# A change to a kernel

A Trainium2 kernel in raw Bass for eight cores. Each change is traced through the code before it is run; then its result is given, and at the end why.

## The inputs

From the reference program:

~~~python
D_MODEL = 1024
BATCH = 8
SEQ = 8192
DEPTH = 2
ATTN_WIDTH = D_MODEL // 2
HGRN_WIDTH = D_MODEL - ATTN_WIDTH
HEAD_DIM = 64
N_ATTN_HEADS = ATTN_WIDTH // HEAD_DIM
HGRN_EXPAND = 128
N_HGRN_HEADS = HGRN_WIDTH // HGRN_EXPAND
HGRN_HEAD_DIM = HGRN_WIDTH // N_HGRN_HEADS
DILATED_CONFIGS = ((128, 1), (512, 4), (2048, 16))
ATTN_BLOCK = 128
ROPE_THETA = 500000.0
ROPE_DIM = HEAD_DIM // 4
HGRN_CHUNK = 64
D_FF = 2816
FFN_RES_WEIGHT = 0.5
DEEPNORM_ALPHA = (2 * DEPTH) ** 0.25
DEEPNORM_BETA = (8 * DEPTH) ** -0.25
LN_EPS = 1e-5
RMS_EPS = 1e-6
N_SUBLAYERS = 3
IN_SPLITS = [int(s) for s in np.cumsum([ATTN_WIDTH] * 3 + [HGRN_WIDTH] * 3)]
IN_COLS = 3 * ATTN_WIDTH + 4 * HGRN_WIDTH
kernel_name = 'hybrid_dilated_attn_hgrn2_macaron'
def setup_inputs(seed: int = 0) -> dict:
    key = jax.random.key(seed)
    ks = jax.random.split(key, 16)
    nrm = jax.random.normal
    x = nrm(ks[0], (BATCH, SEQ, D_MODEL), jnp.float32)
    c = nrm(ks[1], (BATCH, D_MODEL), jnp.float32)
    positions = jnp.broadcast_to(jnp.arange(SEQ, dtype=jnp.int32)[None, :], (BATCH, SEQ))
    ln_g = 1.0 + 0.02 * nrm(ks[2], (DEPTH, N_SUBLAYERS, D_MODEL), jnp.float32)
    ln_b = 0.02 * nrm(ks[3], (DEPTH, N_SUBLAYERS, D_MODEL), jnp.float32)
    ada_w = nrm(ks[4], (DEPTH, D_MODEL, N_SUBLAYERS * 3 * D_MODEL), jnp.float32) * (0.1 * D_MODEL ** -0.5)
    ada_b = 0.02 * nrm(ks[5], (DEPTH, N_SUBLAYERS * 3 * D_MODEL), jnp.float32)
    ffn1_w_in = nrm(ks[6], (DEPTH, D_MODEL, 2 * D_FF), jnp.float32) * D_MODEL ** -0.5
    ffn1_w_out = nrm(ks[7], (DEPTH, D_FF, D_MODEL), jnp.float32) * (D_FF ** -0.5 * DEEPNORM_BETA)
    ffn2_w_in = nrm(ks[8], (DEPTH, D_MODEL, 2 * D_FF), jnp.float32) * D_MODEL ** -0.5
    ffn2_w_out = nrm(ks[9], (DEPTH, D_FF, D_MODEL), jnp.float32) * (D_FF ** -0.5 * DEEPNORM_BETA)
    mix_w_in = nrm(ks[10], (DEPTH, D_MODEL, IN_COLS), jnp.float32) * D_MODEL ** -0.5
    mix_w_out = nrm(ks[11], (DEPTH, D_MODEL, D_MODEL), jnp.float32) * (D_MODEL ** -0.5 * DEEPNORM_BETA)
    hgrn_norm_w = 1.0 + 0.02 * nrm(ks[12], (DEPTH, HGRN_WIDTH), jnp.float32)
    hgrn_lb_logits = 0.5 * nrm(ks[13], (DEPTH, HGRN_WIDTH), jnp.float32)
    return {'x': x, 'c': c, 'positions': positions, 'ln_g': ln_g, 'ln_b': ln_b,
            'ada_w': ada_w, 'ada_b': ada_b,
            'ffn1_w_in': ffn1_w_in, 'ffn1_w_out': ffn1_w_out,
            'ffn2_w_in': ffn2_w_in, 'ffn2_w_out': ffn2_w_out,
            'mix_w_in': mix_w_in, 'mix_w_out': mix_w_out,
            'hgrn_norm_w': hgrn_norm_w, 'hgrn_lb_logits': hgrn_lb_logits}
~~~

## The kernel

This version passes the check below. Parts that the changes do not touch are left out, as marked.

~~~python
import math
from contextlib import ExitStack
import numpy as np
import concourse.bass as bass
import concourse.mybir as mybir
from concourse.bass_utils import run_bass_kernel_spmd
F32 = mybir.dt.float32
BF16 = mybir.dt.bfloat16
I32 = mybir.dt.int32
AF = mybir.ActivationFunctionType
ALU = mybir.AluOpType
D = 1024
NCH = 8
# ... lines 14 to 18 left out
LN_EPS = 1e-5
# ... lines 20 to 33 left out
class Tracker:
    def __init__(self, nc, es):
        self.nc = nc
        self.es = es
# ... lines 38 to 41 left out
        for n in self.engs:
            self.sems[n] = es.enter_context(nc.semaphore("s_" + n))
# ... lines 44 to 70 left out
    def op(self, en, deps, inst_fn):
        if en == "pool" and self.pool_serial:
            self.wait(en, self.last(en))
        self.wait(en, deps)
        inst = inst_fn(self.engs[en])
        self.cnt[en] += 1
        inst.then_inc(self.sems[en], 1)
        return ("e_" + en, self.sems[en], self.cnt[en])
    def last(self, en):
# ... lines 80 to 82 left out
    def dma(self, en, deps, dname, out, in_):
        self.wait(en, deps)
        d = self.dsem(dname, en == "pool")
        self.engs[en].dma_start(out=out, in_=in_).then_inc(d[0], 16)
        d[1] += 16
        return self.dtok(dname)
# ... lines 89 to 92 left out
    def barrier(self):
        toks = self.all_tokens()
        for en in self.engs:
            self.wait(en, toks)
        self.alias = {}
class Buf:
    def __init__(self, t):
        self.t = t
        self.w = {}
        self.r = {}
# ... lines 103 to 120 left out
def opb(tr, en, reads, writes, fn, deps=None):
    tok = tr.op(en, _deps(reads, writes, deps, en), fn)
    _mark(tok, reads, writes)
    return tok
def dmab(tr, en, dname, reads, writes, out, in_, deps=None):
    tok = tr.dma(en, _deps(reads, writes, deps), dname, out, in_)
    _mark(tok, reads, writes)
    return tok
# ... lines 129 to 147 left out
class Builder:
    def __init__(self, S, layers=DEPTH, debug_outs=(), stop_after=None):
        self.S = S
        self.layers = layers
        self.debug_outs = debug_outs
        self.stop_after = stop_after
    def sb(self, es, name, shape, dt):
        self.uid = getattr(self, "uid", 0) + 1
        return es.enter_context(self.nc.sbuf_tensor("sb%d_%s" % (self.uid, name), shape, dt))
    def ps(self, es, name, shape, dt=F32):
        self.uid = getattr(self, "uid", 0) + 1
        return es.enter_context(self.nc.psum_tensor("ps%d_%s" % (self.uid, name), shape, dt))
    def build(self):
        S = self.S
# ... lines 162 to 164 left out
        self.x_in = dt_("x", [S, D], F32, kind="ExternalInput").ap()
# ... lines 166 to 179 left out
        self.xT = [scratch("xT0", [D, S], F32), scratch("xT1", [D, S], F32)]
# ... lines 181 to 183 left out
        self.lnr = scratch("lnr", [2, S], F32)
        self.cosT = scratch("cosT", [128, S], F32)
        self.sinT = scratch("sinT", [128, S], F32)
        with ExitStack() as es:
# ... lines 188 to 190 left out
            self.tr.barrier()
        return nc
    def setup(self, es):
        nc, tr = self.nc, self.tr
        self.ident_f = self.sb(es, "ident_f", [128, 128], F32)
        self.ident_b = self.sb(es, "ident_b", [128, 128], BF16)
        self.ones_b = self.sb(es, "ones_b", [128, 128], BF16)
# ... lines 198 to 211 left out
        es0 = ExitStack()
        cst = self.sb(es0, "cst", [128, NCST], F32)
        t0 = tr.dma("sp", None, "setup_c", cst[:], self.consts_in)
        tok = tr.op("dve", t0, lambda e: e.tensor_copy(out=self.ident_f[:], in_=cst[:, 0:128]))
# ... lines 216 to 220 left out
        tok1 = tr.op("pool", None, lambda e: e.memset(self.ones_b[:], 1.0))
        tok2 = tr.op("pool", None, lambda e: e.memset(self.epst[:, 0:1], LN_EPS / (ALPHA * ALPHA)))
# ... lines 223 to 225 left out
        self.const_tok = [tokc, tok1, tok3, tok4, t0]
        with ExitStack() as es2:
            vraw = self.sb(es2, "vraw", [128, 3, 128], F32)
            pst = self.ps(es2, "pst", [128, 512], F32)
            psa = self.ps(es2, "psa", [128, 512], F32)
# ... lines 231 to 234 left out
            for i in range(3):
                toks.append(tr.dma("sp", None, "setup_v%d" % i, vraw[0:nrow[i], i, :],
                                   self.vecs_in[i * 128:i * 128 + nrow[i], :]))
            tp = None
            for i in range(3):
                tp = tr.op("pe", [toks[i], tok], lambda e: e.transpose(
# ... lines 241 to 246 stand in the diff
                tl = tr.dma("sp", free[cb % 2], "adaw%d" % (cb % 2), buf[:],
                            self.ada_w[0, :, cb * 1024:(cb + 1) * 1024].rearrange("(c p) n -> p c n", p=128))
                tm = None
                for j in range(8):
                    col = cb * 8 + j
                    for kc in range(8):
                        tm = tr.op("pe", [tl, tc], lambda e: e.matmul(
                            psa[:, col:col + 1], lhsT=buf[:, kc, j * 128:(j + 1) * 128], rhs=cond[:, kc:kc + 1],
                            start=(kc == 0), stop=(kc == 7)))
                free[cb % 2] = tm
# ... lines 257 to 263 stand in the diff
                out=self.lbv[:, 4:8], in0=self.vecs[:, V_LB + 4:V_LB + 8], in1=self.vecs[:, V_LB:V_LB + 4], op=ALU.subtract))
            t3 = tr.op("act", t2, lambda e: e.activation(out=self.lbv[:, 4:8], in_=self.lbv[:, 4:8], func=AF.Sigmoid))
            t4 = tr.op("dve", t3, lambda e: e.tensor_scalar(
                out=self.oml[:], in0=self.lbv[:], scalar1=-1.0, scalar2=1.0, op0=ALU.mult, op1=ALU.add))
# ... lines 268 to 273 left out
            tr.barrier()
        es0.close()
    def mod_cols(self, l, sub, g, dep):
        tr = self.tr
        base = l * 72 + sub * 24 + g * 8
# ... lines 279 to 283 left out
        rw = 1.0 if sub == 1 else 0.5
        return tr.op("dve", dep, lambda e: e.tensor_scalar(
            out=o, in0=i, scalar1=1.0, scalar2=rw / ALPHA, op0=ALU.add, op1=ALU.mult))
    def rest_cols(self, dep):
        tok = None
        for l in range(DEPTH):
            for sub in range(3):
                for g in range(3):
                    if l * 72 + sub * 24 + g * 8 >= 40:
                        tok = self.mod_cols(l, sub, g, dep)
        self.combine(tok)
    def combine(self, tlast):
        tr = self.tr
        for l in range(DEPTH):
# ... lines 298 to 301 left out
            ta = tr.op("dve", tlast, lambda e: e.tensor_tensor(
                out=self.cmb[:, d0:d0 + 8], in0=self.vecs[:, g0:g0 + 8], in1=self.msc[:, m0 + 8:m0 + 16], op=ALU.mult))
            tb = tr.op("dve", tlast, lambda e: e.tensor_tensor(
                out=self.cmb[:, d0 + 8:d0 + 16], in0=self.vecs[:, b0:b0 + 8], in1=self.msc[:, m0 + 8:m0 + 16], op=ALU.mult))
            tr.op("dve", [ta, tb], lambda e: e.tensor_tensor(
                out=self.cmb[:, d0 + 8:d0 + 16], in0=self.cmb[:, d0 + 8:d0 + 16], in1=self.msc[:, m0:m0 + 8], op=ALU.add))
    def dump(self, name, ap, shape, dt=F32):
        if not self.debug_outs:
            return
        d = self.nc.dram_tensor("dbg_" + name, list(shape), dt, kind="ExternalOutput").ap()
        self.tr.dma("sp", self.tr.all_tokens(), "dbg", d, ap)
# ... lines 313 to 319 stand in the diff
            cur = 1 - cur
            if self.stop_after == ("ffn", l, 0):
                break
            self.attn(l)
            if self.stop_after == ("attn", l):
                break
            self.mixer_out(l, self.xT[cur], self.xT[1 - cur])
# ... lines 327 to 369 stand in the diff
            xin = [self.sb(es, "to_x%d" % i, [128, NCH, 512], F32) for i in range(2)]
            xo = [self.sb(es, "to_o%d" % i, [128, 4, D], F32) for i in range(2)]
            pss = [self.ps(es, "to_p%d" % i, [128, 512], F32) for i in range(4)]
            ps_free = [None] * 4
            xin_free = [None] * 2
            xo_free = [None] * 2
            nb = 0
            for it in range(S // 512):
                b = it % 2
                tl = tr.dma("sp", xin_free[b], "to_l%d" % b, xin[b][:],
                            src[:, it * 512:(it + 1) * 512].rearrange("(c p) t -> p c t", p=128))
                evs = []
                for j in range(4):
                    for h in range(2):
                        pb = nb % 4
                        nb += 1
                        tp = None
                        for cc in range(4):
                            c = h * 4 + cc
                            tp = tr.op("pe", [tl, ps_free[pb], self.const_tok], lambda e: e.transpose(
                                pss[pb][:, cc * 128:(cc + 1) * 128], xin[b][:, c, j * 128:(j + 1) * 128], self.ident_f[:]))
                        if (j + h) % 2 == 0:
                            te = tr.op("act", [tp, xo_free[b]], lambda e: e.copy(
                                out=xo[b][:, j, h * 512:(h + 1) * 512], in_=pss[pb][:]))
                        else:
                            te = tr.op("dve", [tp, xo_free[b]], lambda e: e.tensor_copy(
                                out=xo[b][:, j, h * 512:(h + 1) * 512], in_=pss[pb][:]))
                        ps_free[pb] = te
                        evs.append(te)
                xin_free[b] = tp
                ts = tr.dma("pool", evs, "to_s%d" % b,
                            self.out[it * 512:(it + 1) * 512, :].rearrange("(j p) d -> p j d", p=128), xo[b][:])
                xo_free[b] = ts
            tr.barrier()
    def rope_setup(self):
        nc, tr, S = self.nc, self.tr, self.S
        CW = min(2048, S)
        PI = math.pi
        with ExitStack() as es:
            posi = Buf(self.sb(es, "r_pi", [128, CW], I32))
            ang = Buf(self.sb(es, "r_ang", [128, CW], F32))
            m1 = Buf(self.sb(es, "r_m1", [128, CW], F32))
            m2 = Buf(self.sb(es, "r_m2", [128, CW], F32))
            cK = Buf(None)
            cK.w = {t[0]: t for t in self.const_tok}
            invf = self.ccol[:, 0:1]
            halfpi = self.ccol[:, 1:2]
            for i in range(S // CW):
                a, b = i * CW, (i + 1) * CW
                dmab(tr, "act", "r_l", [], [posi], posi.t[:], self.pos_in[0:1, a:b].partition_broadcast(128))
                opb(tr, "dve", [posi], [ang], lambda e: e.tensor_copy(out=ang.t[:], in_=posi.t[:]))
                opb(tr, "dve", [cK], [ang], lambda e: e.tensor_scalar(
                    out=ang.t[:], in0=ang.t[:], scalar1=invf, scalar2=None, op0=ALU.mult))
                C1 = 6.28125
                C2 = 2 * PI - C1
                opb(tr, "dve", [ang], [m1], lambda e: e.tensor_scalar(
                    out=m1.t[:], in0=ang.t[:], scalar1=1.0 / (2 * PI), scalar2=None, op0=ALU.mult))
                opb(tr, "dve", [m1], [posi], lambda e: e.tensor_copy(out=posi.t[:], in_=m1.t[:]))
                opb(tr, "dve", [posi], [m1], lambda e: e.tensor_copy(out=m1.t[:], in_=posi.t[:]))
                opb(tr, "dve", [m1], [ang], lambda e: e.scalar_tensor_tensor(
                    out=ang.t[:], in0=m1.t[:], scalar=-C1, in1=ang.t[:], op0=ALU.mult, op1=ALU.add))
                opb(tr, "dve", [m1], [ang], lambda e: e.scalar_tensor_tensor(
                    out=ang.t[:], in0=m1.t[:], scalar=-C2, in1=ang.t[:], op0=ALU.mult, op1=ALU.add))
                opb(tr, "dve", [], [ang], lambda e: e.tensor_scalar(
                    out=ang.t[:], in0=ang.t[:], scalar1=-PI, scalar2=PI, op0=ALU.max, op1=ALU.min))
                opb(tr, "dve", [ang], [m2], lambda e: e.scalar_tensor_tensor(
                    out=m2.t[:], in0=ang.t[:], scalar=-1.0, in1=ang.t[:], op0=ALU.mult, op1=ALU.max))
                opb(tr, "act", [ang], [m1], lambda e: e.activation(out=m1.t[:], in_=ang.t[:], func=AF.Sin))
                opb(tr, "act", [cK], [m2], lambda e: e.activation(out=m2.t[:], in_=m2.t[:], func=AF.Sin, bias=halfpi, scale=-1.0))
                dmab(tr, "act", "r_s1", [m1], [], self.sinT[:, a:b], m1.t[:])
                dmab(tr, "act", "r_s2", [m2], [], self.cosT[:, a:b], m2.t[:])
    def attn(self, l):
        nc, tr, S = self.nc, self.tr, self.S
        NSEG = S // 2048
        NIT = NSEG * 4
        tr.pool_serial = True
        with ExitStack() as es:
            B = lambda name, shape, dt: Buf(self.sb(es, name, shape, dt))
            P = lambda name, shape, dt=F32: Buf(self.ps(es, name, shape, dt))
            cK = Buf(None)
# ... lines 450 to 453 left out
            ht = [B("a_ht%d" % i, [128, NCH, 512], BF16) for i in range(4)]
# ... lines 455 to 471 left out
            pss = [P("a_ps%d" % i, [128, 2, 512]) for i in range(2)]
# ... lines 473 to 494 left out
            def pre(n):
                s_, jl = divmod(n, 4)
# ... lines 497 to 515 left out
                for g in range(2):
# ... lines 517 to 523 left out
                    t1, sh, dest = t1b[g], shb[g], rot[g][s_ % 2]
# ... lines 525 to 539 left out
            def projQK(i_):
                s_, c = divmod(i_, 4)
# ... lines 542 to 565 left out
                for g in range(2):
                    rb = rot[g][s_ % 2]
                    for hh in range(2):
                        src = rb.t[c * 32 + hh * 16:c * 32 + hh * 16 + 16, :]
# ... lines 570 to 586 left out
            def vview(i_):
                s_, c = divmod(i_, 4)
                cc = slice(c * 256, (c + 1) * 256)
                return s_, cc
            def ld16(i_, k):
                s_, cc = vview(i_)
# ... lines 593 to 598 left out
            def ld4(i_, T):
                s_, cc = vview(i_)
# ... lines 601 to 608 left out
            def ld1(i_, T):
                s_, cc = vview(i_)
# ... lines 611 to 621 left out
            NU = len(units)
            def unit_fns(i_):
                s_, c = divmod(i_, 4)
# ... lines 625 to 627 left out
                def kblk(o, b):
                    src = kc_
                    if o == 2:
                        if b < 0:
                            src, b = kp_, b + 16
                        return src, src and src.t[:].rearrange("p (m r) -> p r m", r=16)[:, b, :]
                    if o == 1:
                        T, r = b
                        if T < 0:
                            src, T = kp_, 3
                        return src, src and src.t[:].rearrange("p (t m r) -> p t r m", t=4, r=4)[:, T, r, :]
                    if b < 0:
                        src, b = kp_, 15
# ... lines 641 to 651 left out
                def scores(o, blks):
                    ps = pss[nxt("ps", 2)]
                    has = []
                    for x, b in enumerate(blks):
                        for cp in range(2):
                            src, kap = kblk(o, b if cp == 0 else prev(o, b))
# ... lines 658 to 741 left out
            def phaseB():
# ... lines 743 to 748 left out
                for i_ in range(NIT):
                    s_, c = divmod(i_, 4)
# ... lines 751 to 817 left out
            for i_ in range(NIT):
                ga, na = (phaseA(i_ + 1), 16 + (12 if i_ + 5 < NIT else 0)) if i_ + 1 < NIT else (None, 0)
                done, nb = 0, 2 * NU
# ... lines 821 to 831 left out
            tr.barrier()
        tr.pool_serial = False
    def mixer_out(self, l, src, dst):
        nc, tr, S = self.nc, self.tr, self.S
        T = 512
        NT = S // T
# ... lines 838 to 843 left out
        with ExitStack() as es:
            B = lambda name, shape, dt: Buf(self.sb(es, name, shape, dt))
            P = lambda name, shape, dt=F32: Buf(self.ps(es, name, shape, dt))
            cK = Buf(None)
            cK.w = {t[0]: t for t in self.const_tok + self.lb_tok + self.setup_tok}
            wh = [B("h_w%d" % i, [128, NCH, 512], BF16) for i in range(4)]
            wo = [B("h_wo%d" % i, [128, 2, D], BF16) for i in range(4)]
            ht = [B("h_ht%d" % i, [128, NCH, T], BF16) for i in range(2)]
# ... lines 852 to 858 left out
            SG = [[B("h_SG%d%d" % (h, i), [128, T], BF16) for i in range(2)] for h in range(4)]
# ... lines 860 to 867 left out
            ob = [Buf(ob_t) for _ in range(4)]
# ... lines 869 to 872 left out
            xt = [[B("h_x%d%d" % (i, c), [128, T], F32) for c in range(NCH)] for i in range(2)]
            zb = [B("h_zb%d" % i, [128, T], BF16) for i in range(2)]
            zq = [B("h_zq%d" % i, [128, T], BF16) for i in range(2)]
            mean = B("h_mean", [128, T], F32)
            rstd = B("h_rstd", [128, T], F32)
            msq = rstd
            tri1 = B("h_tri", [64, 4, 128], BF16)
            tri2 = B("h_tri2", [128, 4, 64], BF16)
            rmask = B("h_rm", [128, T], BF16)
            pp = [P("h_pp%d" % i, [128, 512]) for i in range(2)]
# ... lines 883 to 890 stand in the diff
                cnt[k] = v + 1
                return v % n
            for g in (2, 1, 0, 3):
                for hf in range(2):
                    dmab(tr, "pool", "h_w%d%d" % (g, hf), [], [Buf(None)], wh[g].t[:, 4 * hf:4 * hf + 4, :],
# ... lines 896 to 898 left out
            for i in (2, 3, 0, 1):
                dmab(tr, "pool", "h_wo%d" % i, [], [wo[i]], wo[i].t[:],
                     self.w_mix_out[l, i * 256:(i + 1) * 256, :].rearrange("(m p) d -> p m d", p=128))
            opb(tr, "dve", [], [tri1], lambda e: e.memset(tri1.t[:], 1.0))
            for h in range(4):
                opb(tr, "dve", [cK], [tri1], lambda e: e.tensor_copy(out=tri1.t[:, h, 0:64], in_=self.tri[0:64, 0:64]))
                opb(tr, "dve", [cK], [tri2], lambda e: e.tensor_copy(out=tri2.t[64:128, h, :], in_=self.tri[64:128, 64:128]))
# ... lines 906 to 910 left out
            def load_h(j):
                if j < NT:
                    b = j % 2
                    dmab(tr, "sp", "h_lh%d" % b, [], [ht[b]], ht[b].t[:],
                         self.hT[:, j * T:(j + 1) * T].rearrange("(k p) t -> p k t", p=128))
            def load_a(j):
                if j < NT:
                    b = j % 2
                    dmab(tr, "sp", "h_la%d" % b, [], [ma[b]], ma[b].t[:],
                         self.mixT[0:512, j * T:(j + 1) * T].rearrange("(k p) t -> p k t", p=128))
            def load_x(j):
                if j < NT:
                    b = j % 2
                    for q in range(2):
                        dsts = xt[b][4 * q:4 * q + 4]
                        for c in range(4):
                            dmab(tr, "sp", "h_lx%d%d%d" % (b, q, c), [], [dsts[c]], dsts[c].t[:],
                                 src[(4 * q + c) * 128:(4 * q + c + 1) * 128, j * T:(j + 1) * T])
            def proj(j, g, h):
                pq = pp[nxt("pp", 2)]
                hb = ht[j % 2]
                for kc in range(NCH):
                    opb(tr, "pe", [wh[g], hb], [pq], lambda e: e.matmul(
                        pq.t[:], lhsT=wh[g].t[:, kc, h * 128:(h + 1) * 128], rhs=hb.t[:, kc, :],
                        start=(kc == 0), stop=(kc == NCH - 1)))
# ... lines 936 to 939 left out
            def a_qg(j, i):
                h, w = divmod(i, 2)
                dst = SG[h][j % 2] if w else qs[h]
# ... lines 943 to 989 left out
            def b_A(ch):
# ... lines 991 to 1003 left out
                opb(tr, "dve", [psA, tri2], [am], lambda e: e.tensor_tensor(
                    out=a4[64:128, :, 64:128], in0=p4[64:128, :, 64:128], in1=tri2.t[64:128, :, :], op=ALU.mult))
                return am
            def b_U(j, ch):
                x = ex[j % 2]
                opb(tr, "dve", [W, x], [U], lambda e: e.tensor_tensor(
                    out=U.t[:].rearrange("p (h n) -> p h n", h=4), in0=W.t[:].rearrange("p (h n) -> p h n", h=4),
                    in1=x.t[:, :, 2 * ch:2 * ch + 1].to_broadcast([128, 4, 128]), op=ALU.mult))
                sb = STb[nxt("stb", 2)]
                opb(tr, "act", [U], [sb], lambda e: e.copy(out=sb.t[:], in_=U.t[:]))
                return sb
            def b_PS(j, ch):
# ... lines 1016 to 1022 left out
                opb(tr, "dve", [x], [W], lambda e: e.tensor_tensor(
                    out=W.t[:].rearrange("p (h n) -> p h n", h=4), in0=W.t[:].rearrange("p (h n) -> p h n", h=4),
                    in1=x.t[:, :, 2 * ch + 1:2 * ch + 2].to_broadcast([128, 4, 128]), op=ALU.mult))
            def b_O(j, ch, am, sb):
                c0 = ch * 128
                vb = VV[ch][j % 2]
                for h in range(4):
                    hs = slice(h * 128, (h + 1) * 128)
# ... lines 1031 to 1036 left out
            def b_sq(h):
                opb(tr, "act", [ob[h]], [osq[h % 2]], lambda e: e.activation(
                    out=osq[h % 2].t[:], in_=ob_t[:, h, :], func=AF.Square))
            def b_rms(j, h):
                pq = psA if h % 2 == 0 else psO
                r = rt[h % 2]
                opb(tr, "pe", [osq[h % 2], cK], [pq], lambda e: e.matmul(
                    pq.t[:], lhsT=self.ones_h[:], rhs=osq[h % 2].t[:], start=True, stop=True))
                opb(tr, "act", [pq, cK], [r], lambda e: e.activation(
                    out=r.t[:], in_=pq.t[:], func=AF.Ln, bias=self.epsc(RMS_EPS), scale=1.0))
                opb(tr, "act", [], [r], lambda e: e.activation(out=r.t[:], in_=r.t[:], func=AF.Exp, scale=-0.5))
                opb(tr, "pool", [r], [ob[h]], lambda e: e.tensor_tensor(
                    out=ob_t[:, h, :], in0=ob_t[:, h, :], in1=r.t[:], op=ALU.mult))
            def b_go(j, h):
                g = mg[j % 2]
                opb(tr, "dve", [ob[h], SG[h][j % 2], cK], [g], lambda e: e.scalar_tensor_tensor(
# ... lines 1053 to 1058 stand in the diff
                    opb(tr, "pe", [wo[m // 2], s_], [psy], lambda e: e.matmul(
                        psy.t[:], lhsT=wo[m // 2].t[:, m % 2, dc * 128:(dc + 1) * 128], rhs=s_.t[:, m % 4, :],
                        start=(i == 0), stop=(i == 7)))
                opb(tr, "dve", [psy, cK], [x], lambda e: e.scalar_tensor_tensor(
                    out=x.t[:], in0=psy.t[:], scalar=gf(dc), in1=x.t[:], op0=ALU.mult, op1=ALU.add))
                z, q = zb[dc % 2], zq[dc % 2]
                opb(tr, "act", [x], [z], lambda e: e.copy(out=z.t[:], in_=x.t[:]))
                opb(tr, "pool", [x], [q], lambda e: e.tensor_tensor(out=q.t[:], in0=x.t[:], in1=x.t[:], op=ALU.mult))
            def c_st(j, dc):
# ... lines 1068 to 1086 stand in the diff
            load_a(0)
            load_x(1)
            load_a(1)
            C1 = {8: 0, 10: 1, 12: 2, 14: 3, 16: 4, 18: 5}
            C2 = {0: 6, 2: 7}
            BS = {7: 0, 10: 1, 13: 2, 16: 3}
            ok = lambda j: 0 <= j < NT
            for p in range(-1, NT + 2):
                am = None
                for s in range(20):
# ... lines 1097 to 1129 left out
                    if ok(p + 1):
                        if s < 4:
                            a_v(p + 1, s)
                        elif s < 8:
                            a_f(p + 1, s - 4)
                        elif s < 16:
# ... lines 1136 to 1145 left out
                            a_exp(2 * s - 36)
                            a_exp(2 * s - 35)
                    if ok(p - 1):
                        if s in C1:
                            c_mm(p - 1, C1[s])
# ... lines 1151 to 1157 stand in the diff
        which = 0 if sub == 0 else 1
        base = l * 72 + sub * 24
        sh = lambda c: self.msc[:, base + c:base + c + 1]
        sc = lambda c: self.msc[:, base + 8 + c:base + 9 + c]
        gf = lambda c: self.msc[:, base + 16 + c:base + 17 + c]
        nb_ = l * 72 + (sub + 1) * 24
        sh2 = lambda c: self.msc[:, nb_ + c:nb_ + c + 1]
        sc2 = lambda c: self.msc[:, nb_ + 8 + c:nb_ + 9 + c]
        gcol = lambda c: self.vecs[:, V_LNG + (l * 3 + sub) * 8 + c:V_LNG + (l * 3 + sub) * 8 + c + 1]
        bcol = lambda c: self.vecs[:, V_LNB + (l * 3 + sub) * 8 + c:V_LNB + (l * 3 + sub) * 8 + c + 1]
        pg_ = lambda c: self.vecs[:, V_LNG + (l * 3 + 1) * 8 + c:V_LNG + (l * 3 + 1) * 8 + c + 1]
        pb_ = lambda c: self.vecs[:, V_LNB + (l * 3 + 1) * 8 + c:V_LNB + (l * 3 + 1) * 8 + c + 1]
        with ExitStack() as es:
            B = lambda name, shape, dt: Buf(self.sb(es, name, shape, dt))
            P = lambda name, shape, dt=F32: Buf(self.ps(es, name, shape, dt))
            cK = Buf(None)
            cK.w = {t[0]: t for t in self.const_tok + self.setup_tok}
            w_in = self.sb(es, "w_in", [128, NCH, 2 * DFF], BF16)
            w_out = self.sb(es, "w_out", [128, NHC, D], BF16)
            wA = [Buf(w_in) for _ in range(NHC // 2)]
            wB = [Buf(w_out) for _ in range(NHC // 2)]
            ht = [B("f_h%d" % c, [128, T], BF16) for c in range(NCH)]
            hid = [B("f_hid%d" % m, [128, T], BF16) for m in range(NHC)]
            z = [B("f_z%d" % c, [128, T], F32) for c in range(NCH)]
            NXC = 2 if sub == 2 or l + sub == 0 else 3
            xc = [B("f_xc%d" % i, [128, T], F32) for i in range(NXC)]
# ... lines 1184 to 1187 left out
            zsb = B("f_zsb", [128, T], BF16)
            qsb = B("f_qsb", [128, T], BF16)
            mean, rstd = zs, qs
            pren = sub == 2
            mi = [B("f_mi%d" % i, [128, T], F32) for i in range(2)] if pren else None
# ... lines 1193 to 1198 stand in the diff
            pg = [P("f_pg%d" % i, [128, 512]) for i in range(2)]
            pu = [P("f_pu%d" % i, [128, 512]) for i in range(2)]
            py = [P("f_py%d" % i, [128, 512]) for i in range(2)]
            pst = [P("f_ps%d" % i, [128, 512]) for i in range(2)]
            cnt = {}
# ... lines 1204 to 1207 left out
            def rload(t):
                if pren:
                    for i, b in enumerate((mi[t % 2], ri[t % 2])):
                        dmab(tr, "sp", "f_lr%d%d" % (t % 2, i), [], [b], b.t[:],
                             self.lnr[i:i + 1, t * T:(t + 1) * T].partition_broadcast(128))
            def norm(t, b):
                opb(tr, "pool", [mi[t % 2]], [b], lambda e: e.tensor_tensor(
                    out=b.t[:], in0=b.t[:], in1=mi[t % 2].t[:], op=ALU.subtract))
                opb(tr, "dve", [ri[t % 2]], [b], lambda e: e.tensor_tensor(
                    out=b.t[:], in0=b.t[:], in1=ri[t % 2].t[:], op=ALU.mult))
# ... lines 1218 to 1223 stand in the diff
                if pren:
                    norm(t, b)
                    s_, o_ = self.cmb[:, l * 16 + c:l * 16 + c + 1], self.cmb[:, l * 16 + 8 + c:l * 16 + 9 + c]
                opb(tr, "act", [b, cK], [ht[c]], lambda e: e.activation(
                    out=ht[c].t[:], in_=b.t[:], func=AF.Identity, bias=o_, scale=s_))
            def znorm(t, c):
                norm(t, z[c])
                opb(tr, "act", [cK], [z[c]], lambda e: e.activation(
# ... lines 1232 to 1238 stand in the diff
                    for half, pb in ((0, pg[i]), (1, pu[i])):
                        col0 = half * DFF + m * 128
                        for c in range(NCH):
                            opb(tr, "pe", [ht[c], wA[m // 2]], [pb], lambda e: e.matmul(
                                pb.t[:], lhsT=w_in[:, c, col0:col0 + 128], rhs=ht[c].t[:],
                                start=(c == 0), stop=(c == NCH - 1)))
                    s = sg[nxt("sg", 2)]
                    opb(tr, "act", [pg[i]], [s], lambda e: e.activation(out=s.t[:], in_=pg[i].t[:], func=AF.Silu))
                    opb(tr, "dve", [s, pu[i]], [hid[m]], lambda e: e.tensor_tensor(
                        out=hid[m].t[:], in0=s.t[:], in1=pu[i].t[:], op=ALU.mult))
                    yield
            NB = DEPTH * 72 - 40
            PER = 7
            def aload(i):
                if i < 2 * NB:
                    lb, cb = divmod(40 + i // 2, 72)
                    b = aw[i % 2]
                    dmab(tr, "sp", "f_law%d" % (i % 2), [], [b], b.t[:],
                         self.ada_w[lb, (i % 2) * 512:(i % 2 + 1) * 512, cb * 128:(cb + 1) * 128].rearrange("(c p) n -> p c n", p=128))
            def astep(i, t):
                k = i // 2
                a, b = ac[k % 2], aw[i % 2]
                for c in range(4):
                    kc = (i % 2) * 4 + c
                    cn = self.cond[:, kc:kc + 1]
                    if kc == 0:
                        opb(tr, "dve", [b, cK], [a], lambda e: e.tensor_scalar(
                            out=a.t[:], in0=b.t[:, c, :], scalar1=cn, scalar2=None, op0=ALU.mult))
                    else:
                        opb(tr, "dve", [b, cK], [a], lambda e: e.scalar_tensor_tensor(
                            out=a.t[:], in0=b.t[:, c, :], scalar=cn, in1=a.t[:], op0=ALU.mult, op1=ALU.add))
                aload(i + 2)
            def asum(k, t):
                a, o = ac[k % 2], k - t * PER
                opb(tr, "pe", [a, cK], [py[0]], lambda e: e.matmul(
                    py[0].t[:, o:o + 1], lhsT=a.t[:], rhs=self.ones_f[:], start=True, stop=True))
# ... lines 1275 to 1280 stand in the diff
                    if m >= 3 and i < 2 * n1:
                        astep(i, t)
                    if m == 20 and n1 > n0:
                        opb(tr, "dve", [py[0], cK], [adaB], lambda e: e.tensor_tensor(
                            out=self.ada[:, 40 + n0:40 + n1], in0=py[0].t[:, 0:n1 - n0],
                            in1=self.vecs[:, V_ADAB + 40 + n0:V_ADAB + 40 + n1], op=ALU.add))
                    yield
# ... lines 1288 to 1294 stand in the diff
                                xload(t + 1, c)
                        for c in (2 * dc, 2 * dc + 1):
                            hmake(t + 1, c)
                            if c + NXC < NCH:
                                xload(t + 1, c + NXC)
                    pb = py[dc % 2]
                    for m in range(NHC):
                        opb(tr, "pe", [hid[m], wB[m // 2]], [pb], lambda e: e.matmul(
                            pb.t[:], lhsT=w_out[:, m, dc * 128:(dc + 1) * 128], rhs=hid[m].t[:],
                            start=(m == 0), stop=(m == NHC - 1)))
                    zc = z[dc]
                    opb(tr, "dve", [pb, cK], [zc], lambda e: e.scalar_tensor_tensor(
                        out=zc.t[:], in0=pb.t[:], scalar=gf(dc), in1=zc.t[:], op0=ALU.mult, op1=ALU.add))
                    q = qs if dc == 0 else zqt
                    opb(tr, "act", [zc], [q], lambda e: e.activation(out=q.t[:], in_=zc.t[:], func=AF.Square))
                    if dc > 0:
# ... lines 1311 to 1316 stand in the diff
                yield
                yield
                for b, p_ in ((zsb, pst[0]), (qsb, pst[1])):
                    opb(tr, "pe", [b, cK], [p_], lambda e: e.matmul(p_.t[:], lhsT=self.ones_b[:], rhs=b.t[:], start=True, stop=True))
                opb(tr, "act", [pst[0]], [mean], lambda e: e.activation(out=mean.t[:], in_=pst[0].t[:], func=AF.Copy, scale=1.0 / D))
                opb(tr, "act", [pst[0]], [rstd], lambda e: e.activation(out=rstd.t[:], in_=pst[0].t[:], func=AF.Square, scale=1.0 / D))
                opb(tr, "dve", [pst[1]], [rstd], lambda e: e.scalar_tensor_tensor(
                    out=rstd.t[:], in0=pst[1].t[:], scalar=1.0 / D, in1=rstd.t[:], op0=ALU.mult, op1=ALU.subtract))
                yield
                opb(tr, "act", [cK], [rstd], lambda e: e.activation(
                    out=rstd.t[:], in_=rstd.t[:], func=AF.Ln, bias=self.epsc(LN_EPS), scale=1.0))
                opb(tr, "act", [], [rstd], lambda e: e.activation(out=rstd.t[:], in_=rstd.t[:], func=AF.Exp, scale=-0.5))
                yield
                for dc in range(NCH):
                    eng = "dve" if dc % 2 == 0 else "pool"
                    zc = z[dc]
                    opb(tr, eng, [mean], [zc], lambda e: e.tensor_tensor(out=zc.t[:], in0=zc.t[:], in1=mean.t[:], op=ALU.subtract))
# ... lines 1334 to 1339 stand in the diff
                        opb(tr, "act", [zc, cK], [h], lambda e: e.activation(
# ... lines 1341 to 1346 stand in the diff
                        yield
                        yield
# ... lines 1349 to 1356 stand in the diff
                    b = wA[m0 // 2]
                    tok = tr.dma("pool", None, "w_a%d_%d" % (m0 // 2, half), w_in[:, :, c0:c0 + 256],
                                 self.w_ffn_in[which][l, :, c0:c0 + 256].rearrange("(c p) n -> p c n", p=128))
                    b.w[tok[0]] = tok
            for m0 in range(0, NHC, 2):
# ... lines 1362 to 1367 stand in the diff
                    for r_, op_ in ((mi[0], ALU.subtract), (ri[0], ALU.mult)):
                        opb(tr, "dve", [r_], [z[c]], lambda e: e.tensor_tensor(
                            out=z[c].t[:], in0=z[c].t[:], in1=r_.t[:], op=op_))
                opb(tr, "act", [z[c], cK], [ht[c]], lambda e: e.activation(
                    out=ht[c].t[:], in_=z[c].t[:], func=AF.Identity, bias=o_, scale=s_))
            def zfirst():
                for c in range(NCH):
                    opb(tr, "act", [cK], [z[c]], lambda e: e.activation(
                        out=z[c].t[:], in_=z[c].t[:], func=AF.Identity, bias=pb_(c), scale=pg_(c)))
                    yield
                for i in range(16):
                    yield
            pending = zfirst() if pren else None
            if bg:
                aload(0)
                aload(1)
            for t in range(NT):
                g1 = background(mm1(t), t) if bg else mm1(t)
# ... lines 1386 to 1388 left out
            for _ in pending:
                pass
            if bg:
                assert NT * PER >= NB or S < 8192
                for t in range(NT, -(-NB // PER)):
                    for _ in background(iter(range(NHC)), t):
                        pass
                self.rest_cols(list(adaB.w.values()))
            tr.barrier()
# ... lines 1398 to 1439 left out
def kernel(**inputs):
    S = 8192
# ... lines 1442 to 1445 left out
~~~

## The check

Each version is built for the chip and then run in the instruction-level simulator with its race detector on. The run must end, and the outputs must be finite and agree with the reference within bounds. A version can fail by a data race, a semaphore race, a deadlock, NaN or inf, wrong values, a read of memory that it has not written, or a refusal by the build. The simulator fills memory that was never written with NaN and refuses most reads of bytes that still belong to an earlier tile.

## Change 1, to the kernel above

~~~diff
--- before.py
+++ after.py
@@ -241,6 +241,7 @@
                     pst[:, i * 128:i * 128 + nrow[i]], vraw[0:nrow[i], i, :], self.ident_f[0:nrow[i], 0:nrow[i]]))
             tv = tr.op("dve", tp, lambda e: e.tensor_copy(out=self.vecs[:], in_=pst[:, 0:NVEC]))
             tc = tr.op("act", tv, lambda e: e.activation(out=cond[:], in_=self.vecs[:, V_C:V_C + 8], func=AF.Silu))
+            self.rope_setup()
             free = [None, None]
             for cb in range(5):
                 buf = wbuf[cb % 2]
@@ -257,7 +258,6 @@
             ta = tr.op("dve", [tm, tv], lambda e: e.tensor_tensor(
                 out=self.ada[:, 0:40], in0=psa[:, 0:40], in1=self.vecs[:, V_ADAB:V_ADAB + 40], op=ALU.add))
             toks = [self.mod_cols(0, 0, g, ta) for g in range(3)] + [self.mod_cols(0, 1, g, ta) for g in range(2)]
-            self.rope_setup()
             self.setup_tok = toks + [tv, tof]
             t1 = tr.op("pool", [tv], lambda e: e.memset(self.lbv[:], 0.0))
             t2 = tr.op("dve", [t1, tv], lambda e: e.tensor_tensor(
@@ -313,7 +313,6 @@
     def epsc(self, eps):
         return self.epst[:, 0:1] if eps > 2e-6 else self.epst[:, 1:2]
     def run_phases(self):
-        self.transpose_in()
         cur = 0
         for l in range(self.layers):
             self.ffn(l, 0, self.xT[cur], self.xT[1 - cur], hdst=self.hT)
@@ -327,43 +326,12 @@
             cur = 1 - cur
             if self.stop_after == ("mix", l):
                 break
-            self.ffn(l, 2, self.xT[cur], self.xT[1 - cur])
+            last = l == self.layers - 1
+            self.ffn(l, 2, self.xT[cur], self.xT[1 - cur], final=last)
             cur = 1 - cur
+            if last:
+                return
         self.transpose_out(self.xT[cur])
-    def transpose_in(self):
-        nc, tr, S = self.nc, self.tr, self.S
-        with ExitStack() as es:
-            xin = [self.sb(es, "ti_x%d" % i, [128, 4, D], F32) for i in range(2)]
-            xo = [self.sb(es, "ti_o%d" % i, [128, NCH, 512], F32) for i in range(2)]
-            pss = [self.ps(es, "ti_p%d" % i, [128, 512], F32) for i in range(4)]
-            ps_free = [None] * 4
-            xin_free = [None] * 2
-            xo_free = [None] * 2
-            nb = 0
-            for it in range(S // 512):
-                b = it % 2
-                tl = tr.dma("sp", xin_free[b], "ti_l%d" % b, xin[b][:],
-                            self.x_in[it * 512:(it + 1) * 512, :].rearrange("(j p) d -> p j d", p=128))
-                evs = []
-                for c in range(NCH):
-                    pb = nb % 4
-                    nb += 1
-                    tp = None
-                    for j in range(4):
-                        tp = tr.op("pe", [tl, ps_free[pb], self.const_tok], lambda e: e.transpose(
-                            pss[pb][:, j * 128:(j + 1) * 128], xin[b][:, j, c * 128:(c + 1) * 128], self.ident_f[:]))
-                    eng = "act" if c % 2 == 0 else "dve"
-                    if eng == "act":
-                        te = tr.op("act", [tp, xo_free[b]], lambda e: e.copy(out=xo[b][:, c, :], in_=pss[pb][:]))
-                    else:
-                        te = tr.op("dve", [tp, xo_free[b]], lambda e: e.tensor_copy(out=xo[b][:, c, :], in_=pss[pb][:]))
-                    ps_free[pb] = te
-                    evs.append(te)
-                xin_free[b] = tp
-                ts = tr.dma("pool", evs, "ti_s%d" % b,
-                            self.xT[0][:, it * 512:(it + 1) * 512].rearrange("(c p) t -> p c t", p=128), xo[b][:])
-                xo_free[b] = ts
-            tr.barrier()
     def transpose_out(self, src):
         nc, tr, S = self.nc, self.tr, self.S
         with ExitStack() as es:
@@ -883,8 +851,8 @@
             psA = P("h_pA", [128, 512])
             psO = P("h_pO", [128, 512])
             psS = P("h_pS", [128, 512])
-            psy = P("h_py", [128, 512])
-            pst = [P("h_pt%d" % i, [128, 512]) for i in range(2)]
+            psy2 = [P("h_py%d" % i, [128, 512]) for i in range(2)]
+            pst = P("h_pt", [128, 512])
             cnt = {}
             def nxt(k, n):
                 v = cnt.get(k, 0)
@@ -1053,6 +1021,7 @@
                     out=g.t[:, h, :], in0=ob_t[:, h, :], scalar=nwc(h), in1=SG[h][j % 2].t[:], op0=ALU.mult, op1=ALU.mult))
             def c_mm(j, dc):
                 x = xt[j % 2][dc]
+                psy = psy2[dc % 2]
                 mgt, mat = mg[j % 2], ma[j % 2]
                 for i, m in enumerate((0, 1, 2, 3, 4, 5, 6, 7)):
                     s_ = mat if m < 4 else mgt
@@ -1068,19 +1037,22 @@
                 x = xt[j % 2][dc]
                 dmab(tr, "sp", "h_sx%d%d" % (j % 2, dc), [x], [], dst[dc * 128:(dc + 1) * 128, j * T:(j + 1) * T], x.t[:])
                 z, q = zb[dc % 2], zq[dc % 2]
-                for s_, b in ((z, pst[0]), (q, pst[1])):
-                    opb(tr, "pe", [s_, cK], [b], lambda e: e.matmul(
-                        b.t[:], lhsT=self.ones_b[:], rhs=s_.t[:], start=(dc == 0), stop=(dc == NCH - 1)))
+                for s_, o in ((z, 0), (q, 64)):
+                    opb(tr, "pe", [s_, cK], [pst], lambda e: e.matmul(
+                        pst.t[o:o + 64, :], lhsT=self.ones_b[:, 0:64], rhs=s_.t[:], start=(dc == 0), stop=(dc == NCH - 1)))
             def c_fin(j):
-                opb(tr, "act", [pst[0]], [mean], lambda e: e.activation(out=mean.t[:], in_=pst[0].t[:], func=AF.Copy, scale=1.0 / D))
-                opb(tr, "act", [pst[0]], [rstd], lambda e: e.activation(out=rstd.t[:], in_=pst[0].t[:], func=AF.Square, scale=1.0 / D))
-                opb(tr, "dve", [pst[1]], [rstd], lambda e: e.scalar_tensor_tensor(
-                    out=rstd.t[:], in0=pst[1].t[:], scalar=1.0 / D, in1=rstd.t[:], op0=ALU.mult, op1=ALU.subtract))
+                hi = rstd.t[64:128, :]
+                opb(tr, "act", [pst], [mean], lambda e: e.activation(
+                    out=mean.t[0:64, :], in_=pst.t[0:64, :], func=AF.Copy, scale=1.0 / D))
+                opb(tr, "act", [pst], [rstd], lambda e: e.activation(
+                    out=hi, in_=pst.t[0:64, :], func=AF.Square, scale=1.0 / D))
+                opb(tr, "dve", [pst], [rstd], lambda e: e.scalar_tensor_tensor(
+                    out=hi, in0=pst.t[64:128, :], scalar=1.0 / D, in1=hi, op0=ALU.mult, op1=ALU.subtract))
                 opb(tr, "act", [cK], [rstd], lambda e: e.activation(
-                    out=rstd.t[:], in_=rstd.t[:], func=AF.Ln, bias=self.epsc(LN_EPS), scale=1.0))
-                opb(tr, "act", [], [rstd], lambda e: e.activation(out=rstd.t[:], in_=rstd.t[:], func=AF.Exp, scale=-0.5))
+                    out=hi, in_=hi, func=AF.Ln, bias=self.epsc(LN_EPS)[64:128, :], scale=1.0))
+                opb(tr, "act", [], [rstd], lambda e: e.activation(out=hi, in_=hi, func=AF.Exp, scale=-0.5))
                 dmab(tr, "sp", "h_sm", [mean], [], self.lnr[0:1, j * T:(j + 1) * T], mean.t[0:1, :])
-                dmab(tr, "sp", "h_sr", [rstd], [], self.lnr[1:2, j * T:(j + 1) * T], rstd.t[0:1, :])
+                dmab(tr, "sp", "h_sr", [rstd], [], self.lnr[1:2, j * T:(j + 1) * T], rstd.t[64:65, :])
             load_h(0)
             load_h(1)
             load_x(0)
@@ -1151,7 +1123,7 @@
                         if s >= 11 and s - 3 in C1:
                             c_st(p - 1, C1[s - 3])
             tr.barrier()
-    def ffn(self, l, sub, src, dst, hdst=None):
+    def ffn(self, l, sub, src, dst, hdst=None, final=False):
         nc, tr, S = self.nc, self.tr, self.S
         T = 512
         NT = S // T
@@ -1193,6 +1165,7 @@
             ri = [B("f_ri%d" % i, [128, T], F32) for i in range(2)] if pren else None
             hb = [B("f_hb%d" % i, [128, T], BF16) for i in range(2)] if hdst is not None else None
             bg = l == 0 and sub == 0
+            xTb = [Buf(None) for _ in range(NCH)]
             if bg:
                 aw = [B("f_aw%d" % i, [128, 4, 128], F32) for i in range(2)]
                 ac = [B("f_ac%d" % i, [128, 128], F32) for i in range(2)]
@@ -1218,6 +1191,19 @@
             def xload(t, c):
                 b = xc[c % NXC]
                 dmab(tr, "sp", "f_lc%d" % (c % NXC), [], [b], b.t[:], src[c * 128:(c + 1) * 128, t * T:(t + 1) * T])
+            def xnat(t, c, b, name):
+                dmab(tr, "sp", name, [], [b], b.t[:].rearrange("p (k n) -> p k n", n=128),
+                     self.x_in[t * T:(t + 1) * T, c * 128:(c + 1) * 128].rearrange("(k p) n -> p k n", p=128))
+            def turn(t, c, b, store):
+                p_ = pst[c % 2]
+                for k in range(4):
+                    ks_ = slice(k * 128, (k + 1) * 128)
+                    opb(tr, "pe", [b, cK], [p_], lambda e: e.transpose(p_.t[:, ks_], b.t[:, ks_], self.ident_f[:]))
+                opb(tr, "dve", [p_], [b], lambda e: e.tensor_copy(out=b.t[:], in_=p_.t[:]))
+                opb(tr, "act", [b, cK], [ht[c]], lambda e: e.activation(
+                    out=ht[c].t[:], in_=b.t[:], func=AF.Identity, bias=sh(c), scale=sc(c)))
+                if store:
+                    dmab(tr, "sp", "f_sn%d" % (c % NXC), [b], [xTb[c]], src[c * 128:(c + 1) * 128, t * T:(t + 1) * T], b.t[:])
             def hmake(t, c):
                 b = xc[c % NXC]
                 s_, o_ = sc(c), sh(c)
@@ -1232,7 +1218,7 @@
                     out=z[c].t[:], in_=z[c].t[:], func=AF.Identity, bias=pb_(c), scale=pg_(c)))
             def zload(t):
                 for c in range(NCH):
-                    dmab(tr, "sp", "f_lz%d" % c, [], [z[c]], z[c].t[:], src[c * 128:(c + 1) * 128, t * T:(t + 1) * T])
+                    dmab(tr, "sp", "f_lz%d" % c, [xTb[c]], [z[c]], z[c].t[:], src[c * 128:(c + 1) * 128, t * T:(t + 1) * T])
             def mm1(t):
                 for m in range(NHC):
                     i = nxt("pg", 2)
@@ -1275,6 +1261,9 @@
             def background(g, t):
                 n0, n1 = t * PER, min((t + 1) * PER, NB)
                 for m, _ in enumerate(g):
+                    if m == 16 and t + 1 < NT:
+                        for c in range(NXC):
+                            xnat(t + 1, c, xc[c], "f_lc%d" % c)
                     i = 2 * n0 + m - 3
                     if m >= 6 and m % 2 == 0 and i // 2 - 1 < n1:
                         asum(i // 2 - 1, t)
@@ -1288,7 +1277,11 @@
             adaB = Buf(None)
             def mm2(t):
                 for dc in range(NCH):
-                    if t + 1 < NT and dc < 4:
+                    if bg and t + 1 < NT:
+                        turn(t + 1, dc, xc[dc % NXC], True)
+                        if dc + NXC < NCH:
+                            xnat(t + 1, dc + NXC, xc[dc % NXC], "f_lc%d" % (dc % NXC))
+                    elif t + 1 < NT and dc < 4:
                         if dc == 0:
                             rload(t + 1)
                             for c in range(NXC):
@@ -1311,6 +1304,18 @@
                         a = z[0] if dc == 1 else zs
                         opb(tr, "pool", [a, zc], [zs], lambda e: e.tensor_tensor(out=zs.t[:], in0=a.t[:], in1=zc.t[:], op=ALU.add))
                         opb(tr, "dve", [zqt], [qs], lambda e: e.tensor_tensor(out=qs.t[:], in0=qs.t[:], in1=zqt.t[:], op=ALU.add))
+            def put(t, dc):
+                zc, p_ = z[dc], pst[dc % 2]
+                for k in range(4):
+                    ks_ = slice(k * 128, (k + 1) * 128)
+                    opb(tr, "pe", [zc, cK], [p_], lambda e: e.transpose(p_.t[:, ks_], zc.t[:, ks_], self.ident_f[:]))
+                if dc % 2:
+                    opb(tr, "dve", [p_], [zc], lambda e: e.tensor_copy(out=zc.t[:], in_=p_.t[:]))
+                else:
+                    opb(tr, "act", [p_], [zc], lambda e: e.copy(out=zc.t[:], in_=p_.t[:]))
+                dmab(tr, "sp", "f_s%d" % dc, [zc], [],
+                     self.out[t * T:(t + 1) * T, dc * 128:(dc + 1) * 128].rearrange("(k p) n -> p k n", p=128),
+                     zc.t[:].rearrange("p (k n) -> p k n", n=128))
             def tail(t):
                 opb(tr, "act", [zs], [zsb], lambda e: e.copy(out=zsb.t[:], in_=zs.t[:]))
                 opb(tr, "act", [qs], [qsb], lambda e: e.copy(out=qsb.t[:], in_=qs.t[:]))
@@ -1334,6 +1339,11 @@
                     opb(tr, eng, [rstd], [zc], lambda e: e.tensor_tensor(out=zc.t[:], in0=zc.t[:], in1=rstd.t[:], op=ALU.mult))
                     opb(tr, "act", [cK], [zc], lambda e: e.activation(
                         out=zc.t[:], in_=zc.t[:], func=AF.Identity, bias=bcol(dc), scale=gcol(dc)))
+                    if final:
+                        if dc > 0:
+                            put(t, dc - 1)
+                        yield
+                        continue
                     dmab(tr, "sp", "f_s%d" % dc, [zc], [], dst[dc * 128:(dc + 1) * 128, t * T:(t + 1) * T], zc.t[:])
                     if hdst is not None:
                         h = hb[dc % 2]
@@ -1341,6 +1351,9 @@
                             out=h.t[:], in_=zc.t[:], func=AF.Identity, bias=sh2(dc), scale=sc2(dc)))
                         dmab(tr, "sp", "f_sh%d" % (dc % 2), [h], [], hdst[dc * 128:(dc + 1) * 128, t * T:(t + 1) * T], h.t[:])
                     yield
+                if final:
+                    yield
+                    put(t, NCH - 1)
                 if t + 1 < NT:
                     zload(t + 1)
                     if pren:
@@ -1349,8 +1362,12 @@
                         for c in range(NCH):
                             znorm(t + 1, c)
                             yield
-            zload(0)
-            rload(0)
+            if bg:
+                for c in range(NCH):
+                    xnat(0, c, z[c], "f_lz%d" % c)
+            else:
+                zload(0)
+                rload(0)
             for m0 in range(0, NHC, 2):
                 for half in range(2):
                     c0 = half * DFF + m0 * 128
@@ -1362,6 +1379,9 @@
                 dmab(tr, "pool", "w_b%d" % (m0 // 2), [], [wB[m0 // 2]], w_out[:, m0:m0 + 2, :],
                      self.w_ffn_out[which][l, m0 * 128:(m0 + 2) * 128, :].rearrange("(m p) d -> p m d", p=128))
             for c in range(NCH):
+                if bg:
+                    turn(0, c, z[c], False)
+                    continue
                 s_, o_ = sc(c), sh(c)
                 if pren:
                     s_, o_ = self.cmb[:, l * 16 + c:l * 16 + c + 1], self.cmb[:, l * 16 + 8 + c:l * 16 + 9 + c]
~~~

### Trace

1. Hunks in order.
- `setup`: `rope_setup()` moves ahead of the `ada_w` loop; its SBUF tiles, its ACT, DVE and DMA work.
- `run_phases`: `transpose_in` is removed; the last `ffn` gets `final=True` and returns before `transpose_out`.
- `mixer_out`: `psy` becomes two banks, `pst` one bank; `c_mm` picks `psy2[dc % 2]`.
- `c_st`, `c_fin`: sums go to partitions 0:64 and 64:128 of `pst`; `rstd` is formed in `hi`.
- `ffn`: `xTb`, `xnat`, `turn` (banks `pst[c % 2]`, semaphores `f_sn*`); `zload` reads `xTb`.
- `background` loads `xc` at `m == 16`; `mm2` calls `turn`.
- `put` and the `final` branch of `tail`; the prologue calls `xnat` and `turn` into `z`.

2. Moved `rope_setup`. Does it read anything before it is written? It reads `self.ccol` through `cK`, built from `self.const_tok`, which is assigned before the `es2` block. Its four tiles close on return without a barrier. Do later allocations take those bytes? `buf = wbuf[cb % 2]` directly follows `free = [None, None]`, so `wbuf` already exists, and the loop allocates nothing. `tr.barrier()` ends the block. The move touches no shared bytes.

3. Removed `transpose_in`. Its waits on work outside it were `const_tok` on PE and a closing barrier. The setup barrier still precedes `ffn(0, 0)`, and `turn` reads `cK`. `xT[0]` loses its writer. With `bg`, `xload` and `zload(0)` are skipped, so tile 0 of `xT[0]` is never read in that call. `zload(t + 1)` needs tiles 1..15, which `turn(t + 1, dc, ..., True)` writes in `mm2(t)`, t = 0..14. Later phases read `xT[0]` only after `mixer_out` has rewritten it.

4. PSUM count in `mixer_out`: `pp` 2, `psA`, `psO`, `psS`, `psy2` 2, `pst` 1 gives 8 banks, as before. `psy2[dc % 2]` is a `Buf` named in the writes of the matmuls and the reads of the DVE op. `ffn` adds no bank.

5. Two groups in one bank. At dc = 0 the z matmul has `start=True` on `pst.t[0:64, :]`, then the q matmul has `start=True` on `pst.t[64:128, :]`. Does the second clear the bits of the first? The Trainium skill, "PSUM — Partial Sum Buffer", states that a first matmul clears the bank only over the quadrants it writes, and warns about groups sharing a quadrant. Here z covers quadrants 0-1 and q quadrants 2-3, so they share none. dc = 1..7 accumulate in both halves. Both matmuls use K = 128 rows from partition 0, so they are column tiles, not row tiles; the output start 64 is one of 0/32/64/96.

6. `c_fin` operands. Square reads `pst.t[0:64, :]` and writes `rstd.t[64:128, :]`: 64 partitions each, both starts on a quadrant boundary. Every partition of a half holds the same column sum, since `lhsT` is ones, so the shift keeps the value. Whether ScalarE may start input and output on different partitions, the Trainium skill does not say; the point stays open as a build risk. The DVE op has one PSUM input and one SBUF input, both at 64. The Ln bias `epsc(LN_EPS)[64:128, :]` starts where `hi` starts. `h_sm` reads `mean.t[0:1, :]`, written by the Copy; `h_sr` reads `rstd.t[64:65, :]`, inside `hi`.

7. Bank conflict in `c_fin`? ACT reads `pst` partitions 0:64, DVE reads 64:128. The DVE op lists `[rstd]` as written, whose last writer is the Square, so it waits on that ACT count, which also covers the earlier Copy. The next tile's dc = 0 matmuls write `[pst]` and meet both readers' marks. `_deps` is left out; the same write-after-write pattern carries `norm` and `tail`.

8. `xnat` and `turn` layout. `b[p, k*128+n] = x[t*512+k*128+p, c*128+n]`. Transposing block k gives `p_[n, k*128+p]`: feature on the partition, token `k*128+p` on the free axis, which is the `xT` layout. Four fp32 transposes fill 2 KiB, one bank, with nothing accumulated. The DVE copy into `b` waits on the last transpose through `p_`, which also ends PE's reads of `b`.

9. Prologue. `xnat(0, c, z[c], "f_lz%d")` fills `z[c]`; `turn(0, c)` uses `pst[0], pst[1], pst[0], ...`, and c = 2 waits on the DVE copy of c = 0 as reader of `pst[0]`. `z[c]` ends transposed, as `mm2(0)` needs. `sh(c)`, `sc(c)` come under the setup barrier.

10. `xc` by hand, NXC = 2. At m = 16 of `mm1(t)`: chunks 0, 1 of tile t+1 into `xc[0]`, `xc[1]`. dc = 0: turn `xc[0]`, store on `f_sn0`, load chunk 2 into `xc[0]`, which waits on the ACT read and the store as readers. dc = 5: turn `xc[1]`, load chunk 7. dc = 6, 7: no load. One DMA is in flight per `f_lc`/`f_sn` name, because each reload waits for the previous full count. At t = 15 nothing is loaded or turned. `ht[dc]` is rewritten only after the `mm1(t)` matmuls that read it. NB = 104, ceil(104/7) = 15 < NT = 16, so the trailing `background` loop is empty.

11. Does `turn` in `mm2(t)` overwrite `pst` under `tail(t-1)`? The statistics are matmul, then ACT and DVE reads, with no `yield` between them, and all name `pst[0]`, `pst[1]` as `Buf`s. A `turn` cannot be traced in between, and it waits on those readers. The driver lines 1386 to 1388 are left out.

12. DRAM read after write. `zload(t + 1)` reads bytes that an earlier DMA on the same queue stored. The Trainium skill, "DMA: Bandwidth & Descriptors", warns that a shared queue does not order them. `turn` marks `[xTb[c]]` as written with the `f_sn` token, and `zload` lists `[xTb[c]]` as read, so SP waits for completion. For c = 0 the count also is not shared in flight (step 10). In other calls `xTb` is empty and the phase barrier orders `src`.

13. `put`. At dc = 1, `put(t, 0)` transposes the finished `z[0]` into `pst[0]`, whose statistics readers were traced earlier and are waited on. The copy back uses ACT for even and DVE for odd dc, each on its own bank. `put(t, 7)` follows the loop. `zc[p, k*128+n]` then holds token `k*128+p`, feature `dc*128+n`, matching the `(k p) n -> p k n` view of `out`. `zload(t + 1)` writes `z[c]` after the `f_s` store as reader. One extra `yield` is added; the trailing `for _ in pending` drains the last tail, and `tr.barrier()` covers the stores. All 16 × 8 blocks of `out` are written.

14. Weighing. No fault follows from the printed lines. The riskiest new access is the `zload` read of `xT[0]` after the in-phase store, closed by `[xTb[c]]` in both `dmab` calls. Residual risks are a build refusal of the partition-shifted Square in step 6 and the unseen interleaving driver. The version is expected to pass.

Verdict before the run: it passes the check (chance of passing: 77 in 100).

### Result

The version passed the check.

## Why change 1 passed

A near version failed with a data race:

~~~text
PsumBankConflict: PSUM bank conflict (core 0): DVE READ(ps89_f_ps0) and the earlier Activation READ(ps89_f_ps0) both use PSUM bank 6, partitions 0-31, and nothing orders them: the earlier instruction is Activation instruction #23 and engine DVE is only synchronized with Activation instructions through #22.
Prior Instruction I-652 : ACT Activation out=[dt.bfloat16@sb30_f_h0_set:[[512, 128], [1, 512]]] in=[dt.float32@ps89_f_ps0_set:[[512, 128], [1, 512]], dt.float32@sb10_msc_set:[[144, 128], [1, 1]], dt.float32@sb10_msc_set+8:[[144, 128], [1, 1]], 0] func=ActivationFunctionType.Identity  update:S[s_act]++1
[cut]
~~~

From that version to this one:

~~~diff
--- before.py
+++ after.py
@@ -1200,7 +1200,7 @@
                     ks_ = slice(k * 128, (k + 1) * 128)
                     opb(tr, "pe", [b, cK], [p_], lambda e: e.transpose(p_.t[:, ks_], b.t[:, ks_], self.ident_f[:]))
-                opb(tr, "act", [p_, cK], [ht[c]], lambda e: e.activation(
-                    out=ht[c].t[:], in_=p_.t[:], func=AF.Identity, bias=sh(c), scale=sc(c)))
                 opb(tr, "dve", [p_], [b], lambda e: e.tensor_copy(out=b.t[:], in_=p_.t[:]))
+                opb(tr, "act", [b, cK], [ht[c]], lambda e: e.activation(
+                    out=ht[c].t[:], in_=b.t[:], func=AF.Identity, bias=sh(c), scale=sc(c)))
                 if store:
                     dmab(tr, "sp", "f_sn%d" % (c % NXC), [b], [xTb[c]], src[c * 128:(c + 1) * 128, t * T:(t + 1) * T], b.t[:])
~~~

The new `turn` fills one PSUM bank with four transposes, and two results come from it: `b` and `ht[c]`. The near version let both engines read the bank: an ACT activation with `in_=p_.t[:]`, then the DVE `tensor_copy(out=b.t[:], in_=p_.t[:])`. Both list `p_` only as read and write different buffers, so nothing made DVE wait for ACT. The message names this pair: I-652, an Identity from `ps89_f_ps0` into `sb30_f_h0`, is Activation instruction #23, while DVE was synchronized only through #22.

The rule comes from the Trainium skill, "PSUM — Partial Sum Buffer": two engines on one bank and quadrant at once collide, two reads included, and colliding readers mostly get wrong data. The message agrees with it.

In this version's `turn` only DVE reads `p_`. ACT reads the SBUF copy, `opb(tr, "act", [b, cK], [ht[c]], ...)` with `in_=b.t[:]`, and so waits on the copy. The ACT and DVE reads of PSUM in the other changed functions, as printed, stay apart: `tail` reads `pst[0]` on ACT and `pst[1]` on DVE, ordered through `[rstd]`; `put` uses one engine per bank; `c_fin` reads quadrants 0-1 on ACT and 2-3 on DVE. The pass is a simulator result; the chip was not run.

The trace in hindsight. No step's finding is false. Steps 5, 7, 8, 12 and 13 carried the forecast. The single-reader question was asked for `c_fin` and `put` but never for `turn`, where the near version broke: step 8 checked only the DVE copy against the transposes and step 10 noted the ACT read of `xc`, so step 14 ranked `zload` as riskiest instead. The result settles, for build and simulator only, the partition-shifted Square of step 6 and the interleaving doubt. Resting on left-out lines, among others: step 2 (`wbuf`, `ccol`, allocations after the loop), step 7 (`_deps`), step 11 (the driver).

To carry over. When a change gives a PSUM tile two consumers on different engines, check that they are ordered or touch different banks or quadrants, even when both only read; a tracker of read and write lists may add no wait between two readers.
